# A change to a kernel

A Trainium2 kernel in raw Bass. Each change is traced through the code before it is run; then its result is given, and at the end why.

## The inputs

From the reference program:

~~~python
D_MODEL = 1024
BATCH = 1
SEQ = 256
DEPTH = 2
N_MEM = 256
HEAD_DIM = 64
ROPE_THETA = 500000.0
ROPE_FRACTION = 4
RMS_EPS = 1e-6
NEG_INF = -1e30
TINY = 1e-20
DSA_HEADS = 8
DSA_IDX_HEADS = 8
DSA_IDX_DIM = 32
DSA_TOPK = 256
DSA_QBLOCK = 128
MOBA_HEADS = 8
MOBA_BLOCK = 256
MOBA_TOPK = 3
MOBA_QBLOCK = 32
NSA_HEADS = 16
NSA_GROUPS = 4
NSA_CMP_LEN = 32
NSA_CMP_STRIDE = 16
NSA_SEL_LEN = 64
NSA_SEL_TOPK = 16
NSA_WINDOW = 512
NSA_QBLOCK = 32
NSA_FORCE = 1e4
MEM_HEADS = 4
MEM_HEAD_DIM = 128
D_FF = ((8 * D_MODEL + 3 * 256 - 1) // (3 * 256)) * 256
AB_SIZES = (DSA_HEADS * HEAD_DIM, HEAD_DIM, HEAD_DIM, DSA_IDX_HEADS * DSA_IDX_DIM, DSA_IDX_DIM, DSA_IDX_HEADS, MOBA_HEADS * HEAD_DIM, MOBA_HEADS * HEAD_DIM, MOBA_HEADS * HEAD_DIM)
AB_WIDTH = sum(AB_SIZES)
AB_MIX_WIDTH = (DSA_HEADS + MOBA_HEADS) * HEAD_DIM
C_SIZES = (NSA_HEADS * HEAD_DIM,) + (NSA_GROUPS * HEAD_DIM,) * 6 + (NSA_HEADS * 3,)
C_WIDTH = sum(C_SIZES)
C_MIX_WIDTH = NSA_HEADS * HEAD_DIM
def setup_inputs(seed=0):
    out = dict(first_inputs(seed))
    for name, value in second_inputs(seed + 1).items():
        if name != "x":
            out[name + "_2"] = value
    return out
def setup_inputs(seed=0):
    import zlib
    import numpy as np
    out = dict(_drawn_inputs(seed))
    spreads = {}
    factors = {'norm_mem': 8.0,
     'norm_mem_src': 8.0,
     'dsa_q_norm': 8.0,
     'dsa_k_norm': 8.0,
     'moba_q_norm': 8.0,
     'moba_k_norm': 6.549,
     'nsa_q_norm': 8.0,
     'nsa_kcmp_norm': 8.0,
     'nsa_ksel_norm': 8.0,
     'nsa_kwin_norm': 8.0,
     'nsa_cmp_pos_k': 8.0,
     'mem_q_norm': 8.0,
     'mem_k_norm': 8.0,
     'norm1_g_2': 3.481,
     'pool_scale_2': 8.0,
     'conv_b_2': 14.545,
     'rg_b_r_2': 44.74,
     'rg_b_i_2': 64.0,
     'norm2_g_2': 12.571,
     'router_group_b_2': 28.091,
     'router_expert_b_2': 44.747,
     'norm_f_g_2': 8.164}
    for name, (base, spread) in spreads.items():
        noise = np.random.default_rng([zlib.crc32(name.encode()), seed]).standard_normal(out[name].shape)
        drawn = base * np.exp(spread * noise) if base else spread * noise
        out[name] = jnp.asarray(drawn.astype(out[name].dtype))
    for name, factor in factors.items():
        out[name] = (out[name] * factor).astype(out[name].dtype)
    return out
~~~

## The kernel

This version passes the check below. Parts that the changes do not touch are left out, as marked.

~~~python
from contextlib import ExitStack
import math
import numpy as np
import concourse.bass as bass
from concourse import mybir
F32 = mybir.dt.float32
F32R = mybir.dt.float32r
I32 = mybir.dt.int32
ALU = mybir.AluOpType
ACT = mybir.ActivationFunctionType
AX = mybir.AxisListType.X
P = 128
T = 256
C = T // P
D = 1024
KC = D // P
# ... lines 17 to 24 left out
HEADS_SQUARED = ("a", "bq", "bk", "mk0", "memq0", "memq0b", "keys", "q0", "q1", "mk1", "memq1", "memq1b")
# ... lines 26 to 55 left out
        self.unit, self.units, self.pair, self.last = unit, -(-k // 4), pair, last
        self.end = unit + self.units
        self.done_act, self.done_dve = done_act, done_dve
# ... lines 59 to 61 left out
        self.slabs, self.loads, self.width, self.dmas = [], [], [], []
        self.act = self.dve = 0
        self.turns, self.turn_act, self.turn_dve = 0, [0], [0]
        self.turn_in_scores = set()
        self.items = self.outs = self.emptied = 0
    def product(self, w, width, k=KC, evac="both", first=0, pair=None):
        out = []
        for c0 in range(first, first + width, 512):
            n = min(512, first + width - c0)
            self.act += evac == "both"
            self.dve += 1 if evac == "both" else 2
            pair = (self.slabs[-1].pair + 1 if self.slabs else 0) % 2 if pair is None or out else pair
            last = next((v for v in reversed(self.slabs) if v.pair == pair), None)
            s = Slab(w, c0, n, k, evac, len(self.width), pair, last, self.act, self.dve)
            self.slabs.append(s)
            self.loads.append(s)
            self.width += [min(4, k) * n] * s.units
            self.dmas += [1] * s.units
            out.append(s)
        return out
# ... lines 82 to 105 left out
        batch = self.turns
# ... lines 107 to 109 left out
        run = Run(n, per, self.item(n), self.outs, batch, self.emptied, tiles)
# ... lines 111 to 124 left out
        self.first, self.last = 2, n - 1
class Experts:
    def __init__(self, base):
        self.base, self.end = base, base + 6 * N_RUN
# ... lines 129 to 137 left out
        self.prob, self.masked, self.probt = tiles
        self.n, self.per, self.first, self.outs, self.batch, self.banks = n, per, first, outs, batch, banks
class Branch:
    def __init__(self, q, k, nk, bias, v, out):
        self.q, self.k, self.nk, self.bias, self.v, self.out = q, k, nk, bias, v, out
class Item:
    def __init__(self, branches, scale, weight=None, first=None):
        self.branches, self.scale, self.weight, self.first = branches, scale, weight, first
        self.at = (0, branches[0].nk)
        self.width = branches[0].nk + branches[1].nk
def build(nc, a, out):
    ctx = ExitStack()
    with ctx:
# ... lines 151 to 155 left out
        def flag(name):
            if name not in flags:
                flags[name] = sem(name)
            return flags[name]
# ... lines 160 to 163 left out
        ahi, alo = sb("ahi", [P, KC, T], F32R), sb("alo", [P, KC, T], F32R)
        bhi, blo = sb("bhi", [P, KC, T], F32R), sb("blo", [P, KC, T], F32R)
        z = sb("z", [P, 9216])
        feat = sb("feat", [P, 5120])
# ... lines 168 to 186 left out
        row_scale, half_scale, half_scale2 = (sb(n, [P, C]) for n in ("row_scale", "half_scale", "half_scale2"))
        mem_scale = sb("mem_scale", [P, C])
        q_sum, q_y, q_t, q_u = (sb(n, [P, 2 * C])[:, :] for n in ("q_sum", "q_y", "q_t", "q_u"))
# ... lines 190 to 203 left out
        psum = [ctx.enter_context(nc.psum_tensor(f"bank{i}", [P, 512], F32)) for i in range(8)]
        G, TB, SCB = psum[0:4], psum[4:6], psum[6:8]
# ... lines 206 to 213 left out
        hi_done, lo_done, unit_used = (sem(n) for n in ("hi_done", "lo_done", "unit_used"))
        slab_act, slab_dve = sem("slab_emptied_act"), sem("slab_emptied_dve")
        turned, turn_act, turn_dve = sem("turned"), sem("turn_emptied_act"), sem("turn_emptied_dve")
        scored, item_masked, exped = sem("scored"), sem("item_masked"), sem("exped")
        item_weighed, prob_scaled, pved = sem("item_weighed"), sem("prob_scaled"), sem("pved")
        heads_hi, heads_lo = sem("heads_hi"), sem("heads_lo")
# ... lines 220 to 227 left out
        L = [{}, {}]
# ... lines 229 to 368 left out
        def last_bank(c, n):
            return TB[n] if c else y_bank(N_GRP + 1, n)
        def rows_of(t_, g):
            return t_[:, :, P * (g % 2):P * (g % 2) + P]
        def bank_of(s, c):
# ... lines 374 to 379 stand in the diff
            return SCB[0] if c == 0 else G[2 * (1 - L[1]["vg"][0].pair)]
        def key_blocks(v, half_):
            return v[DH * half_:DH * half_ + DH, 0:P].rearrange("p (b a n) -> p b a n", b=2, a=2)[:, :, half_, :]
        def pair(view, first):
# ... lines 384 to 409 left out
        JOBSM = [pair(ZM, P * i) for i in range(4)]
# ... lines 411 to 421 left out
        def items0():
            out_ = []
            for q0, k0, one_key, bias, v0, dv, chunk in ((2048, 3072, False, causal, BV, DH, 4), (1024, 768, True, dsa_bias, AV, 0, 0)):
                for h in range(8):
                    r = slice(DH * (h % 2), DH * (h % 2) + DH)
                    branches = []
                    for c in range(C):
                        nk = P * (c + 1)
# ... lines 430 to 435 left out
        def items1():
            out_ = []
            for h0 in (0, 2, 8, 10):
                for h, c in [(h0 + i + (4 + (i ^ 1) - i if second else 0), c) for i in range(2) for c in range(C) for second in range(2)]:
                    (jq, half_), g = place1(h), h // 4
                    r = slice(DH * half_, DH * half_ + DH)
                    nk, q = P * (c + 1), 2048 + T * jq + P * c
                    branches = [Branch(feat[r, q:q + P], keys[r, T * (g // 2):T * (g // 2) + nk], nk, causal[:, c, 0:nk],
# ... lines 444 to 449 left out
        def items_mem(l):
            return [Item([Branch(feat[:, T * h + P * c:T * h + P * (c + 1)], memk[l][:, h, :], T, zero[:, :],
                                 [memv[l][:, b, P * h:P * h + P] for b in range(C)],
                                 G[h // 2][:, T * (h % 2) + P * c:T * (h % 2) + P * c + P]) for c in range(C)], P ** -0.5)
                    for h in range(4)]
        mem_q_scale = s_t[:, 48:56].rearrange("p (c h) -> p c h", c=C)
        mem_bias = s_u[:, 48:56].rearrange("p (h c) -> p h c", c=C)
        mem_max = s_y[:, 48:56].rearrange("p (h c) -> p h c", c=C)
# ... lines 458 to 466 left out
        def _(sp):
# ... lines 468 to 495 left out
            def load_slab(s):
                for i in range(s.units):
                    u, nk, part = s.unit + i, min(4, s.k), s.order[i]
# ... lines 499 to 598 left out
        def _(pool):
# ... lines 600 to 614 left out
                                        base=P * c - (CMP_LEN - 1), pattern=[[-CMP_STRIDE, 1]], channel_multiplier=1))
            for t in range(16):
                ins = pool.memset(numbers[:, t:t + 1], 1.0 / (t + 1))
            ins.then_inc(flag("masks_ready"), 1)
# ... lines 619 to 625 stand in the diff
                    step(pool.tensor_tensor(q_t, q_y, q_y, ALU.mult))
                    step(pool.tensor_tensor(q_u, q_t, q_sum, ALU.mult))
                    step(pool.tensor_scalar(q_u, q_u, 1.5, None, ALU.add))
# ... lines 629 to 637 stand in the diff
                    for n in range(2):
                        nk = it.branches[n].nk
                        pn = p_[:, it.at[n]:it.at[n] + nk]
                        inv = item_inv[:, 2 * t + n:2 * t + n + 1]
                        if it.weight is None:
                            ins = pool.tensor_tensor(pn, pn, inv.broadcast_to([P, nk]), ALU.mult)
                        else:
                            ins = pool.tensor_scalar(pn, pn, inv, it.weight[:, n:n + 1], ALU.mult, ALU.mult)
                    ins.then_inc(prob_scaled, 1)
# ... lines 647 to 670 left out
            pool.wait_ge(slab_act, L[0]["in"][1].done_act)
            pool.wait_ge(slab_dve, L[0]["in"][1].done_dve)
# ... lines 673 to 679 left out
            ins.then_inc(flag("qk_ready0"), 1)
            for n, v, first, g in ((1, vq, 20, N_BQ), (2, vk, 36, N_BK)):
                pool.wait_ge(flag("head_scales"), n + 1)
                norm_heads(v, first, [(v, g)]).then_inc(flag("qk_ready0"), 1)
# ... lines 684 to 690 stand in the diff
            pool.memset(KCT, 0.0)
            pool.memset(POST_GROUP, 0.0).then_inc(flag("cmp_cleared"), 1)
            pool.wait_ge(flag("keys_normed"), 1)
            keys_ = ((heads(Z1, KSEL, 4, DH), N_KS), (heads(Z1, KWIN, 4, DH), N_KW))
            for v, g in keys_:
                ins = pool.tensor_tensor(v, v, gains[:, g, :].unsqueeze(1).unsqueeze(1).broadcast_to([P, C, 4, DH]), ALU.mult)
# ... lines 697 to 700 left out
            for n, last in ((0, L[1]["q0turn"] + 2), (1, L[1]["q1turn2"] + 1)):
                pool.wait_ge(flag("q_plain1"), n + 1)
                pool.wait_ge(turned, last)
                rope(heads(Z1, NQ + 512 * n, 8, DH), ROPET1).then_inc(flag("q_roped1"), 1)
# ... lines 705 to 711 stand in the diff
            pool.wait_ge(turn_act, plan.turn_act[N["uturn"] + 6])
            for g, w in enumerate(POOL_WINDOWS):
                p_, src, span = POOLT[:, g, :], UPT[:, g, :], 1
                cur = src
                while span < w:
                    nxt = pool_sum[0] if cur is not pool_sum[0] else pool_sum[1]
# ... lines 718 to 729 left out
            pool.wait_ge(slab_dve, N["out"][0].done_dve)
# ... lines 731 to 777 left out
        def _(act):
            step = Chain(act, act_step)
            at = [0]
# ... lines 781 to 795 left out
            def product(slabs, dst, src=bank_of, scale=True, ahead=2):
                for s in slabs:
                    split_to(s.end + ahead)
                    if s.evac == "both":
                        act.wait_ge(unit_used, s.end)
                        act.activation(dst(s, 0), src(s, 0), ACT.Copy, scale=row_scale[:, 0:1] if scale is True else scale
                                       ).then_inc(slab_act, 1)
            def to_t(base, batches, gain, dst):
                for b in batches:
                    act.wait_ge(turned, base + b + 1)
                    bank = turn_bank(base + b)
                    for n in range(2):
                        k = 2 * b + n
                        ins = act.activation(dst[:, k, :], bank[:, T * n:T * n + T], ACT.Copy,
                                             scale=gain(k) if callable(gain) else gain)
                    ins.then_inc(turn_act, 1)
            def squares(src, tag, scratch=2048, first=0):
                for c in range(C):
                    ins = act.activation(z[:, scratch + D * c:scratch + D * c + D], src[:, c, :], ACT.Square,
                                         accum_out=sumsq[:, first + c:first + c + 1])
# ... lines 816 to 825 left out
            def attention(items, run, banks, apart=False, between=None):
                n, per = run.n, run.per
                def exp_item(i):
                    it, g = items[i], run.first + i
# ... lines 830 to 832 left out
                    for m in range(2):
                        a_, b_ = it.at[m], it.at[m] + it.branches[m].nk
                        ins = act.activation(run.prob[g % 4][:, a_:b_], run.masked[g % 2][:, a_:b_], ACT.Exp, scale=-1.0,
                                             bias=item_min[:, 2 * i + m:2 * i + m + 1],
                                             accum_out=item_sum[:, 2 * i + m:2 * i + m + 1])
                    ins.then_inc(exped, 1)
                for t in range(0, n + 8, 2):
                    if t >= 8 and (t - 6) % per == 0:
                        k = banks[(t - 6) // per - 1]
                        act.wait_ge(pved, run.outs + t - 6)
                        act.activation(head_rows(k, apart)[0], G[k][:, :].rearrange("p (k t) -> p k t", k=2),
                                       ACT.Copy).then_inc(heads_hi, 1)
                    if t < n:
                        exp_item(t)
                    if 0 <= t - 4 < n:
                        i = t - 3
                        act.wait_ge(turned, run.batch + i + 1)
                        if i >= 2:
                            act.wait_ge(pved, run.outs + i - 1)
                        w = items[i].width
                        act.activation(run.probt[1][:, 0:w], TB[(run.batch + i) % 2][:, 0:w], ACT.Copy).then_inc(turn_act, 1)
# ... lines 854 to 856 left out
                        between(t)
            def mem_attention(run, banks):
                for t in range(8):
                    if t < 4:
# ... lines 861 to 867 stand in the diff
                    i = t - 3
                    if 0 <= i < 4 and i % 2:
                        act.wait_ge(turned, run.batch + i + 1)
                        if i >= 2:
                            act.wait_ge(pved, run.outs + i - 1)
                        act.activation(run.probt[1], TB[(run.batch + i) % 2][:, :], ACT.Copy).then_inc(turn_act, 1)
                    if t >= 5 and t % 2:
                        k = banks[(t - 5) // 2]
                        act.wait_ge(pved, run.outs + t - 3)
                        act.activation(ahi[:, 2 * k:2 * k + 2, :], G[k][:, :].rearrange("p (k t) -> p k t", k=2),
                                       ACT.Copy).then_inc(heads_hi, 1)
            def ff_up_out(b, j, static=True):
                for c in range(C):
                    if c == 0:
                        act.wait_ge(unit_used, ff_gu_unit(j))
                        if not static or ff_n(j) >= 1:
                            act.wait_ge(ff_silu, ff_n(j))
                    act.activation(silu[:, c, 0, :], up_bank(b, j, c)[:, 0:FB], ACT.Tanh, scale=half_scale[:, c:c + 1]).then_inc(ff_tanh, 1)
            def ff_hidden(j, dst=FHI):
                act.wait_ge(ff_turned, ff_n(j) + 1)
                act.activation(dst, SCB[0][:, :].rearrange("p (f t) -> p f t", f=2), ACT.Copy).then_inc(ff_hi, 1)
# ... lines 889 to 998 left out
            for l in range(2):
# ... lines 1000 to 1006 left out
                if l == 0:
# ... lines 1008 to 1039 left out
                    def relu(i):
                        g, nk = s["index"] + i, P * (i // 8 + 1)
# ... lines 1042 to 1065 left out
                else:
# ... lines 1067 to 1108 left out
                    def compressed(t):
# ... lines 1110 to 1115 left out
                        if t == 12:
                            v = M[1]["v"]
                            act.wait_ge(unit_used, v.end)
                            act.activation(memv[1][:, 0, :], bank_of(v, 0), ACT.Copy, scale=mem_scale[:, 0:1]).then_inc(slab_act, 1)
# ... lines 1120 to 1122 left out
                act.wait_ge(slab_dve, M[l]["kv"][-1].done_dve)
                act.activation(zv(4944, 512), memk_rows[l], ACT.Square).then_inc(flag("heads_squared"), 1)
# ... lines 1125 to 1130 left out
                act.wait_ge(slab_dve, s["out"][-1].done_dve)
                squares(x, f"memq{l}")
                zm = lambda s_, c: ZM[:, c, s_.c0:s_.c0 + 256]
                product(s["mq"][0:1], zm, scale=1.0)
                for b in range(2):
                    act.wait_ge(turned, M[l]["kturn"] + 2)
                    act.activation(memo[:, 2048 * l + 512 * b:2048 * l + 512 * b + 512],
# ... lines 1138 to 1152 stand in the diff
                to_t(s["fturn"], range(2), gain_of(G_FFN[l]), bhi)
                product(s["mo"][1:2], None)
                to_t(s["fturn"], range(2, 4), gain_of(G_FFN[l]), bhi)
                act.wait_ge(slab_dve, s["mo"][-1].done_dve)
                squares(x, f"ffn{l}")
                split_to(at[0] + 1)
                act.wait_ge(flag("rows_scaled"), ROWS_SCALED.index(f"ffn{l}") + 1)
# ... lines 1160 to 1165 left out
            act.wait_ge(flag("rows_scaled"), ROWS_SCALED.index("mix2") + 1)
            for n in range(5):
                product(N["in"][n:n + 1], lambda s_, c: ZA[:, n, c, :])
                if n == 3:
                    act.wait_ge(flag("minus_abs_lambda"), 1)
                    act.activation(LAM[:, 1, :], LAM[:, 1, :], ACT.Exp).then_inc(flag("exp_lambda"), 1)
# ... lines 1172 to 1175 left out
            for k in range(8):
# ... lines 1177 to 1184 left out
                bank = TB[(N["gturn"] + k) % 2]
# ... lines 1186 to 1225 left out
            for n in range(2):
                for c in range(C):
                    act.wait_ge(slab_dve, N["out"][n].done_dve - 1 + c)
                    part = zv(2048, D)[:, c, 512 * n:512 * n + 512]
# ... lines 1230 to 1241 left out
            for n in range(2):
                for c in range(C):
                    act.wait_ge(scatter_added, 4 * N_GRP + 2 * n + c + 1)
                    part = zv(2048, D)[:, c, 512 * n:512 * n + 512]
# ... lines 1246 to 1248 left out
            act.wait_ge(flag("rows_scaled"), ROWS_SCALED.index("final") + 1)
            for n in range(2):
                half = XN[:, 0, 512 * n:512 * n + 512]
                act.activation(half, half, ACT.Copy, scale=row_scale[:, 0:1]).then_inc(flag("out_ready0"), 1)
        @block.vector
        def _(dve):
            step = Chain(dve, dve_step)
            at = [0]
            def lo(u, slot, n):
                dve.wait_ge(hi_done, u + 1)
                dve.tensor_tensor(wlo[slot][:, 0:n], raw[slot][:, 0:n], whi[slot][:, 0:n].bitcast(F32),
                                  ALU.subtract).then_inc(lo_done, 1)
            def split_to(end):
# ... lines 1262 to 1268 stand in the diff
                    dve.wait_ge(hi_done, u + 1)
                ins = dve.tensor_tensor(wlo[u % RING][:, half], raw[u % RING][:, half], whi[u % RING][:, half].bitcast(F32), ALU.subtract)
# ... lines 1271 to 1276 stand in the diff
                                  ALU.subtract).then_inc(lo_done, 1)
            def product(slabs, dst, src=bank_of, scale=True, ahead=2):
                for s in slabs:
                    split_to(s.end + ahead)
                    dve.wait_ge(unit_used, s.end)
                    if s.evac == "both":
                        if scale is None:
                            dve.tensor_copy(dst(s, 1), src(s, 1)).then_inc(slab_dve, 1)
                        else:
                            dve.tensor_scalar(dst(s, 1), src(s, 1), (row_scale if scale is True else scale)[:, 1:2], None,
                                              ALU.mult).then_inc(slab_dve, 1)
                    else:
                        for c in range(C):
                            if dst is None:
                                xs = x[:, c, s.c0:s.c0 + s.width]
                                dve.tensor_tensor(xs, xs, bank_of(s, c), ALU.add).then_inc(slab_dve, 1)
                            else:
                                dst(s, c)
                if slabs[-1].evac == "dve":
                    dve.wait_ge(slab_dve, slabs[-1].done_dve)
# ... lines 1297 to 1335 left out
            def to_t(base, batches, gain, hi_, dst):
                for b in batches:
                    dve.wait_ge(turn_act, plan.turn_act[base + b + 1])
                    bank = turn_bank(base + b)
# ... lines 1340 to 1345 left out
            def turns(base, n, dst):
                for b in range(n):
                    dve.wait_ge(turned, base + b + 1)
                    dve.tensor_copy(dst(b), turn_bank(base + b)[:, :]).then_inc(turn_dve, 1)
                dve.wait_ge(turn_dve, plan.turn_dve[base + n])
# ... lines 1351 to 1377 left out
            def attention(items, run, banks, apart=False, between=None, ahead=None, late=None):
                n, per = run.n, run.per
                def mask_item(i):
                    it, g = items[i], run.first + i
# ... lines 1382 to 1384 left out
                    for m, b_ in enumerate(it.branches):
                        s_ = slice(it.at[m], it.at[m] + b_.nk)
# ... lines 1387 to 1393 left out
                for t in range(0, n + 10, 2):
                    if t < n:
                        mask_item(t)
                    if t >= 10 and (t - 8) % per == 0:
# ... lines 1398 to 1401 left out
                        dve.tensor_tensor(lo_, G[k][:, :].rearrange("p (k t) -> p k t", k=2), hi_.bitcast(F32),
                                          ALU.subtract).then_inc(heads_lo, 1)
# ... lines 1404 to 1407 left out
                    if 0 <= t - 4 < n:
                        i = t - 4
                        dve.wait_ge(turned, run.batch + i + 1)
                        if i >= 2:
                            dve.wait_ge(pved, run.outs + i - 1)
                        w = items[i].width
                        dve.tensor_copy(run.probt[0][:, 0:w], TB[(run.batch + i) % 2][:, 0:w]).then_inc(turn_dve, 1)
# ... lines 1415 to 1418 left out
                        if 0 <= i < n:
                            weigh_item(i)
                    if between and not apart:
                        between(t)
# ... lines 1423 to 1433 stand in the diff
            def mem_attention(l, run, second_turn, banks):
                def weigh(i):
                    dve.wait_ge(exped, run.first + i + 1)
# ... lines 1437 to 1478 stand in the diff
                    dve.wait_ge(ff_tanh, 2 * n + c + 1)
                    if c == 0 and (not static or n >= 1):
                        dve.wait_ge(ff_turned, n)
                    gate, up, t1 = up_bank(b, j, c)[:, 0:FB], up_bank(b, j, c)[:, FB:2 * FB], silu[:, c, 1, :]
# ... lines 1483 to 1487 left out
            def ff_hidden(b, j, hi_=FHI, dst=FLO):
                dve.wait_ge(ff_hi, b.start + j + 1)
                dve.tensor_tensor(dst, SCB[0][:, :].rearrange("p (f t) -> p f t", f=2), hi_.bitcast(F32),
                                  ALU.subtract).then_inc(ff_lo, 1)
# ... lines 1492 to 1652 left out
            for l in range(2):
                s = L[l]
                row_scales(f"mix{l}")
                if l == 0:
# ... lines 1657 to 1684 left out
                    def logit(i):
                        c, h, g = i // 8, i % 8, s["index"] + i
                        nk = P * (c + 1)
# ... lines 1688 to 1695 left out
                    def best_keys(t):
                        c, part = t // 4, t % 4
                        nk = P * (c + 1)
# ... lines 1699 to 1735 left out
                else:
# ... lines 1737 to 1805 left out
                    def compressed(t):
# ... lines 1807 to 1812 left out
                        if t == 13:
                            v = M[1]["v"]
                            dve.wait_ge(unit_used, v.end)
                            dve.tensor_scalar(memv[1][:, 1, :], bank_of(v, 1), mem_scale[:, 1:2], None, ALU.mult).then_inc(slab_dve, 1)
                        if t == 34:
                            split_to(M[1]["v"].end + 2)
                    def second_turn(t):
# ... lines 1820 to 1832 left out
                to_t(s["mturn"], range(2), gain_of(G_MEM[l]), bhi, blo)
                product(s["out"][1:2], None)
                split_to(s["mq"][0].end + 1)
                to_t(s["mturn"], range(2, 4), gain_of(G_MEM[l]), bhi, blo)
                split_to(s["mq"][0].end + 2)
# ... lines 1838 to 1846 stand in the diff
                product(s["mo"][0:1], None)
                to_t(s["fturn"], range(2), gain_of(G_FFN[l]), bhi, blo)
                product(s["mo"][1:2], None, ahead=1)
                split_to(s["mo"][1].end + 2)
                to_t(s["fturn"], range(2, 4), gain_of(G_FFN[l]), bhi, blo)
# ... lines 1852 to 2084 left out
        def _(pe):
# ... lines 2086 to 2089 left out
            def unit_ready(u):
                pe.wait_ge(lo_done, u + 1)
            def banks_emptied(s):
                if s.last:
                    pe.wait_ge(slab_act, s.last.done_act)
                    pe.wait_ge(slab_dve, s.last.done_dve)
            def half_group(s, n, lhi, llo, upper=None):
# ... lines 2097 to 2099 left out
                if n % 4 == 0:
                    unit_ready(s.unit + i)
                slot = (s.unit + i) % RING
                for k in (2 * h, 2 * h + 1):
                    kk, w = 4 * s.order[i] + k, slice(s.width * k, s.width * k + s.width)
                    rows_hi_, rows_lo_ = upper if upper and kk >= 4 else (lhi, llo)
                    ins = mm3(bank_of(s, c), rows_hi_[:, kk, P * c:P * c + P], rows_lo_[:, kk, P * c:P * c + P],
# ... lines 2107 to 2113 stand in the diff
                    for i in range(s.units):
                        u, nk = s.unit + i, min(4, s.k)
                        unit_ready(u) if u else pe.wait_ge(flag("first_lo"), 1)
                        if left is not None:
                            emptied(left + 2 * i + 1)
                        if ready:
                            ready(i)
                        wh, wl = (w[u % RING][:, 0:nk * s.width].rearrange("p (k n) -> p k n", k=nk) for w in (whi, wlo))
                        for c in range(C):
                            if between:
                                between(group)
                            group += 1
                            for k in range(nk):
                                kk = 4 * s.order[i] + k
                                if u == 0 and (c, k) == (0, 2):
                                    unit_ready(u)
                                if left is not None and (c, k) == (0, 2):
                                    emptied(left + 2 * i + 2)
                                if halfway and k == 2:
                                    halfway(group - 1)
# ... lines 2134 to 2148 stand in the diff
                            w = slice(s.width * k, s.width * k + s.width)
                            ins = mm3(bank_of(s, c), lhi[:, k, P * c:P * c + P], llo[:, k, P * c:P * c + P],
                                      whi[slot][:, w], wlo[slot][:, w], k == 0, k == s.k - 1)
                ins.then_inc(unit_used, 1)
            def turn_free(n):
                if n >= 2:
                    if plan.turn_act[n - 1]:
                        pe.wait_ge(turn_act, plan.turn_act[n - 1])
                    if plan.turn_dve[n - 1]:
                        pe.wait_ge(turn_dve, plan.turn_dve[n - 1])
                return turn_bank(n)
            def emptied(n):
                pe.wait_ge(turn_act, plan.turn_act[n]) if plan.turn_act[n] else None
                pe.wait_ge(turn_dve, plan.turn_dve[n]) if plan.turn_dve[n] else None
            def to_t(base, nk, src):
                for b in range(nk // 2):
                    bank = turn_free(base + b)
# ... lines 2166 to 2168 left out
                    ins.then_inc(turned, 1)
                emptied(base + nk // 2)
            def half_t(base, part, src, sem_, count):
                pe.wait_ge(sem_, count)
                for b in (2 * part, 2 * part + 1):
                    bank = turn_free(base + b)
# ... lines 2175 to 2178 left out
            def turns(base, jobs, drain=True):
                for b in range(len(jobs) // 2):
                    bank = turn_free(base + b)
                    for n in range(2):
                        for c in range(C):
                            ins = pe.transpose(bank[:, T * n + P * c:T * n + P * c + P], jobs[2 * b + n](c), ident[:, :])
                    ins.then_inc(turned, 1)
                if drain:
                    emptied(base + len(jobs) // 2)
            def attention(items, run, between=None, outs_free=None, behind=None):
                n = run.n
                def turn_item(i):
                    pe.wait_ge(prob_scaled, run.outs + i + 1)
                    bank = turn_free(run.batch + i)
# ... lines 2193 to 2195 left out
                for t in range(0, n + 6, 2):
                    if t < n:
                        g = run.first + t
                        pe.wait_ge(item_masked, g) if t else pe.wait_ge(exped, g)
                        for m in range(2):
                            for i in (t, t + 1):
                                it = items[i]
                                b_ = it.branches[m]
# ... lines 2204 to 2210 left out
                    if 0 <= t - 6 < n:
# ... lines 2212 to 2218 left out
                        for m in range(2):
                            blocks_ = len(items[two[0]].branches[m].v)
                            for b in range(blocks_):
                                for i in two:
                                    it = items[i]
                                    b_ = it.branches[m]
                                    a_ = it.at[m] + P * b
                                    ins = pe.matmul(b_.out, b_.v[b], run.probt[i % 2][:, a_:a_ + P], start=b == 0 and not it.first,
                                                    stop=b == blocks_ - 1 and (m == 1 or not it.first))
                                    if m == 1 and b == blocks_ - 1:
                                        ins.then_inc(pved, 1)
                    if 0 <= t - 4 < n:
                        turn_item(t - 3)
# ... lines 2232 to 2250 stand in the diff
                        bank = turn_free(run.batch + i)
                        for b in range(4):
                            ins = pe.transpose(bank[:, P * b:P * b + P], run.prob[i][:, P * b:P * b + P], ident[:, :])
                        ins.then_inc(turned, 1)
                    if 0 <= t - 4 < 4:
                        i = t - 4
                        emptied(run.batch + i + 1)
# ... lines 2258 to 2261 left out
                        ins.then_inc(pved, 1)
# ... lines 2263 to 2354 left out
            for l in range(2):
# ... lines 2356 to 2420 left out
                else:
                    def keys_between(group):
# ... lines 2423 to 2426 left out
                        if group == 9:
                            turns(s["cmpkvturn"], JOBSC, drain=False)
                            bank = turn_free(s["posturn"])
# ... lines 2430 to 2453 left out
                    def vg_between(group):
                        if group == 0:
                            pe.wait_ge(flag("cmp_k_ready"), 1)
                            bank = turn_free(s["kcturn"])
# ... lines 2458 to 2480 left out
                    def compressed(t):
# ... lines 2482 to 2484 left out
                        if t in (2, 4):
# ... lines 2486 to 2488 left out
                            bank = turn_free(s["cmpturn"] + c)
# ... lines 2490 to 2494 left out
                    def out_half(n):
                        if n % 4 == 0:
                            pe.wait_ge(heads_lo, s["heads"].banks + 2 + n // 2)
                        half_group(s["out"][0], n, ahi, alo)
                    def values_out(t):
                        if t == 22:
                            pe.wait_ge(slab_act, M[1]["v"].done_act)
                            pe.wait_ge(slab_dve, M[1]["v"].done_dve)
# ... lines 2503 to 2510 left out
                def mq_between(group):
                    if group == 1:
                        half_t(s["mturn"], 1, xsrc, slab_dve, s["out"][1].done_dve)
                    if group == 3:
                        pe.wait_ge(flag("mem_k_normed"), l + 1)
                        turns(M[l]["kturn"], [lambda c, h=h: memk_rows[l][:, c, P * h:P * h + P] for h in range(4)], drain=False)
                    if group == 6:
# ... lines 2518 to 2524 stand in the diff
                two_banks(s["mo"][0], ahi, alo, lambda: pe.wait_ge(heads_lo, s["mheads"].banks + 2))
                product(s["mo"][1:2], ahi, alo, between=lambda group:
                        half_t(s["fturn"], 0, xsrc, slab_dve, s["mo"][0].done_dve) if group == 1 else None)
                s["ff"].left = s["fturn"]
                emptied(s["fturn"] + 2)
                following = N["hturn"] if l else L[1]["hturn"]
                blocks(s["ff"], lambda: half_t(s["fturn"], 1, xsrc, slab_dve, s["mo"][1].done_dve),
                       lambda: half_t(following, 0, xsrc, flag(f"ff_added{l}"), 1))
            def slab_turns(n):
                s_ = N["in"][n]
                pe.wait_ge(slab_act, s_.done_act)
                pe.wait_ge(slab_dve, s_.done_dve)
                turns(N["uturn"] + 2 * n, [lambda c, k=k: ZA[:, n, c, P * k:P * k + P] for k in range(4)], drain=False)
# ... lines 2538 to 2543 left out
            def gate_matmuls(k):
                pe.wait_ge(flag("convolved"), k + 1)
                bank = turn_free(N["gturn"] + k)
# ... lines 2547 to 2557 left out
            def pooled_between(group):
                if group == 4:
                    pe.wait_ge(flag("pooled"), 1)
                    for b in range(2):
                        bank = turn_free(N["yturn"] + b)
# ... lines 2563 to 2734 left out
~~~

## The check

Each version is built for the chip and then run in the instruction-level simulator with its race detector on. The run must end, and the outputs must be finite and agree with the reference within bounds. A version can fail by a data race, a semaphore race, a deadlock, NaN or inf, wrong values, a read of memory that it has not written, or a refusal by the build. The simulator fills memory that was never written with NaN and refuses most reads of bytes that still belong to an earlier tile.

## Change 1, to the kernel above

~~~diff
--- before.py
+++ after.py
@@ -374,6 +374,8 @@
             return G[2 * s.pair + c][:, 0:s.width]
         def turn_bank(n):
             return (SCB if n in plan.turn_in_scores else TB)[n % 2]
+        def mem_score_bank(run, i):
+            return SCB[(run.first + i) % 2] if i < 2 else G[i]
         def gain_of(g):
             return lambda k: cols[:, 0, 8 * g + k:8 * g + k + 1]
         def cmp_bank(c):
@@ -619,7 +621,6 @@
             def mem_q_scales(l):
                 by_token = lambda v: v.rearrange("p (c h) -> p c h", c=C)
                 pool.wait_ge(flag("heads_squared"), HEADS_SQUARED.index(f"memq{l}b") + 1)
-                step(pool.tensor_tensor(by_token(q_sum), by_token(q_sum), half_scale2[:, :].unsqueeze(2).broadcast_to([P, C, 2]), ALU.mult))
                 step(pool.tensor_scalar(q_sum, q_sum, -0.5 / P, -0.5 * EPS, ALU.mult, ALU.add))
                 step(pool.tensor_scalar(q_y.bitcast(I32), q_sum.bitcast(I32), -0.5, SEED, ALU.mult, ALU.add))
                 for _ in range(3):
@@ -629,9 +630,9 @@
                     step(pool.tensor_tensor(q_y, q_y, q_u, ALU.mult))
                 pool.tensor_tensor(mem_q_scale[:, :, 2:4], by_token(q_y), half_scale[:, :].unsqueeze(2).broadcast_to([P, C, 2]),
                                    ALU.mult).then_inc(flag("mem_q_scaled"), 1)
-            def scale_probs(items, run, first=0):
+            def scale_probs(items, run, only=None):
                 for t, it in enumerate(items):
-                    if t < first:
+                    if only is not None and t != only:
                         continue
                     p_ = run.prob[(run.first + t) % 4]
                     pool.wait_ge(item_weighed, run.outs + t + 1)
@@ -684,7 +685,7 @@
                 pool.wait_ge(flag("qk_ready0"), n + 1)
             scale_probs(items0(), L[0]["heads"])
             mem_q_scales(0)
-            scale_probs(items_mem(0), L[0]["mheads"], 2)
+            scale_probs(items_mem(0), L[0]["mheads"], 1)
             pool.wait_ge(flag("rows_scaled"), ROWS_SCALED.index("mix1") + 1)
             pool.memset(VBLK, 0.0)
             pool.memset(HID, 0.0)
@@ -705,7 +706,7 @@
                 pool.wait_ge(flag("q_roped1"), n + 1)
             scale_probs(items1(), L[1]["heads"])
             mem_q_scales(1)
-            scale_probs(items_mem(1), L[1]["mheads"], 2)
+            scale_probs(items_mem(1), L[1]["mheads"], 1)
             pool.wait_ge(pved, L[1]["mheads"].outs + 4)
             pool.memset(GATEW, 0.0).then_inc(flag("gate_weights_zeroed"), 1)
             pool.wait_ge(turned, N["uturn"] + 10)
@@ -861,7 +862,7 @@
                         g = run.first + t
                         act.wait_ge(item_masked, g + 1)
                         for m in range(2):
-                            ins = act.activation(run.prob[t][:, T * m:T * m + T], SCB[g % 2][:, T * m:T * m + T], ACT.Exp,
+                            ins = act.activation(run.prob[t][:, T * m:T * m + T], mem_score_bank(run, t)[:, T * m:T * m + T], ACT.Exp,
                                                  scale=mem_q_scale[:, m, t:t + 1], bias=mem_bias[:, t, m:m + 1],
                                                  accum_out=item_sum[:, 2 * t + m:2 * t + m + 1])
                         ins.then_inc(exped, 1)
@@ -1138,15 +1139,16 @@
                                    TB[(M[l]["kturn"] + b) % 2][:, :], ACT.Copy).then_inc(turn_act, 1)
                 head_squares([(heads(ZM, 0, 2, P), heads(zv(2048, 512), 0, 2, P))], s["mq"][0:1], f"memq{l}")
                 split_to(s["mo"][0].end)
-                act.wait_ge(unit_used, s["mq"][1].end)
-                for c, rows_ in enumerate((bank_of(s["mq"][1], 0), zm(s["mq"][1], 1))):
+                act.wait_ge(flag("mem_queries_row0"), l + 1)
+                for c in range(C):
                     if c:
-                        act.wait_ge(slab_dve, s["mq"][1].done_dve)
+                        act.activation(zm(s["mq"][1], 0), bank_of(s["mq"][1], 0), ACT.Copy).then_inc(slab_act, 1)
+                        act.wait_ge(unit_used, s["mq"][1].end)
+                    rows_ = bank_of(s["mq"][1], c)
                     for h in range(2):
                         ins = act.activation(zv(2048, 512)[:, c, 256 + P * h:256 + P * h + P], rows_[:, P * h:P * h + P],
-                                             ACT.Square, accum_out=q_sum[:, 2 * c + h:2 * c + h + 1])
+                                             ACT.Square, scale=row_scale[:, c:c + 1], accum_out=q_sum[:, 2 * c + h:2 * c + h + 1])
                 ins.then_inc(flag("heads_squared"), 1)
-                act.activation(zm(s["mq"][1], 0), bank_of(s["mq"][1], 0), ACT.Copy).then_inc(slab_act, 1)
                 mem_attention(s["mheads"], (0, 1))
                 split_to(s["mo"][-1].end)
                 product(s["mo"][0:1], None)
@@ -1262,7 +1264,7 @@
                 while at[0] < min(end, E.base):
                     lo(at[0], at[0] % RING, plan.width[at[0]])
                     at[0] += 1
-            def half_lo(part):
+            def half_lo(part, left_done=None):
                 u = at[0]
                 half = slice(UNIT // 2 * part, UNIT // 2 * part + UNIT // 2)
                 if part == 0:
@@ -1271,6 +1273,8 @@
                 if part:
                     ins.then_inc(lo_done, 1)
                     at[0] += 1
+                elif left_done:
+                    ins.then_inc(left_done, 1)
             def expert_lo(u):
                 dve.wait_ge(hi_done, u + 1)
                 dve.tensor_tensor(wlo[u % RING][:, :], RAW[plan.raw_slot(u)], whi[u % RING][:, :].bitcast(F32),
@@ -1423,11 +1427,12 @@
                         between(t + 1)
                     if late:
                         late(t)
-            def mem_q_norm(l, n):
+            def mem_q_norm(l, n, before_roots):
                 dve.wait_ge(flag("heads_squared"), HEADS_SQUARED.index(f"memq{l}") + 1)
                 ss = s_mean[:, 0:2 * C].rearrange("p (c h) -> p c h", c=C)
                 step(dve.tensor_reduce(ss, heads(zv(2048, 512), 256 * n, 2, P), AX, ALU.add))
                 step(dve.tensor_tensor(ss, ss, half_scale2[:, :].unsqueeze(2).broadcast_to([P, C, 2]), ALU.mult))
+                before_roots()
                 rsqrt(2 * C, P)
                 step(dve.tensor_tensor(mem_q_scale[:, :, 2 * n:2 * n + 2], s_y[:, 0:2 * C].rearrange("p (c h) -> p c h", c=C),
                                        half_scale[:, :].unsqueeze(2).broadcast_to([P, C, 2]), ALU.mult))
@@ -1437,42 +1442,47 @@
                     dve.reciprocal(item_inv[:, 2 * i:2 * i + 2], item_sum[:, 2 * i:2 * i + 2]).then_inc(item_weighed, 1)
                 def scale_item(i):
                     dve.wait_ge(item_weighed, run.outs + i + 1)
+                    if i == 2:
+                        dve.wait_ge(prob_scaled, run.outs + 2)
                     for m in range(2):
                         pm = run.prob[i][:, T * m:T * m + T]
                         ins = dve.tensor_tensor(pm, pm, item_inv[:, 2 * i + m:2 * i + m + 1].broadcast_to([P, T]), ALU.mult)
                     ins.then_inc(prob_scaled, 1)
-                for t in range(8):
-                    if t < 4:
-                        g = run.first + t
-                        dve.wait_ge(scored, g + 1)
-                        step(dve.tensor_reduce(mem_max[:, t, :], SCB[g % 2][:, :].rearrange("p (c n) -> p c n", c=C), AX, ALU.max))
-                        if t == 2:
-                            weigh(1)
-                            scale_item(1)
-                            dve.wait_ge(flag("mem_q_scaled"), l + 1)
-                        dve.scalar_tensor_tensor(out=mem_bias[:, t, :], in0=mem_max[:, t, :], scalar=-1.0, in1=mem_q_scale[:, :, t],
-                                                 op0=ALU.mult, op1=ALU.mult).then_inc(item_masked, 1)
-                    if t == 0:
-                        dve.wait_ge(turned, second_turn + 1)
-                        dve.tensor_copy(feat[:, 512:1024], turn_bank(second_turn)[:, :]).then_inc(turn_dve, 1)
-                    if t == 1:
-                        weigh(0)
-                        scale_item(0)
-                    if 3 <= t < 5:
-                        weigh(t - 1)
-                    i = t - 3
-                    if 0 <= i < 4 and i % 2 == 0:
-                        dve.wait_ge(turned, run.batch + i + 1)
-                        if i >= 2:
-                            dve.wait_ge(pved, run.outs + i - 1)
-                        dve.tensor_copy(run.probt[0], TB[(run.batch + i) % 2][:, :]).then_inc(turn_dve, 1)
-                    if t in (4, 5):
-                        half_lo(t - 4)
-                    if t >= 5 and t % 2:
-                        k = banks[(t - 5) // 2]
-                        dve.wait_ge(heads_hi, run.banks + (t - 5) // 2 + 1)
-                        dve.tensor_tensor(alo[:, 2 * k:2 * k + 2, :], G[k][:, :].rearrange("p (k t) -> p k t", k=2),
-                                          ahi[:, 2 * k:2 * k + 2, :].bitcast(F32), ALU.subtract).then_inc(heads_lo, 1)
+                def peak(t):
+                    dve.wait_ge(scored, run.first + t + 1)
+                    step(dve.tensor_reduce(mem_max[:, t, :], mem_score_bank(run, t)[:, :].rearrange("p (c n) -> p c n", c=C), AX, ALU.max))
+                    if t == 2:
+                        dve.wait_ge(flag("mem_q_scaled"), l + 1)
+                    dve.scalar_tensor_tensor(out=mem_bias[:, t, :], in0=mem_max[:, t, :], scalar=-1.0, in1=mem_q_scale[:, :, t],
+                                             op0=ALU.mult, op1=ALU.mult).then_inc(item_masked, 1)
+                def turned_prob(i):
+                    dve.wait_ge(turned, run.batch + i + 1)
+                    if i >= 2:
+                        dve.wait_ge(pved, run.outs + i - 1)
+                    dve.tensor_copy(run.probt[0], TB[(run.batch + i) % 2][:, :]).then_inc(turn_dve, 1)
+                def heads_out(n):
+                    k = banks[n]
+                    dve.wait_ge(heads_hi, run.banks + n + 1)
+                    dve.tensor_tensor(alo[:, 2 * k:2 * k + 2, :], G[k][:, :].rearrange("p (k t) -> p k t", k=2),
+                                      ahi[:, 2 * k:2 * k + 2, :].bitcast(F32), ALU.subtract).then_inc(heads_lo, 1)
+                peak(0)
+                peak(1)
+                dve.wait_ge(turned, second_turn + 1)
+                dve.tensor_copy(feat[:, 512:1024], turn_bank(second_turn)[:, :]).then_inc(turn_dve, 1)
+                weigh(0)
+                scale_item(0)
+                weigh(1)
+                peak(2)
+                peak(3)
+                turned_prob(0)
+                for i in (2, 3):
+                    weigh(i)
+                    scale_item(i)
+                turned_prob(2)
+                half_lo(0, flag("mem_out_left_lo"))
+                heads_out(0)
+                half_lo(1)
+                heads_out(1)
             def ff_silu_(b, j, static=True):
                 n = b.start + j
                 for c in range(C):
@@ -1838,9 +1848,10 @@
                 row_scales(f"memq{l}")
                 zm = lambda s_, c: ZM[:, c, s_.c0:s_.c0 + 256]
                 product(s["mq"][0:1], zm, scale=None)
-                mem_q_norm(l, 0)
-                dve.wait_ge(turned, s["mqturn"] + 1)
-                dve.tensor_copy(feat[:, 0:512], turn_bank(s["mqturn"])[:, :]).then_inc(turn_dve, 1)
+                def first_queries():
+                    dve.wait_ge(turned, s["mqturn"] + 1)
+                    dve.tensor_copy(feat[:, 0:512], turn_bank(s["mqturn"])[:, :]).then_inc(turn_dve, 1)
+                mem_q_norm(l, 0, first_queries)
                 product(s["mq"][1:2], zm, scale=None, ahead=0)
                 mem_attention(l, s["mheads"], s["mqturn"] + 1, (0, 1))
                 split_to(s["mo"][-1].end)
@@ -2107,7 +2118,7 @@
                               whi[slot][:, w], wlo[slot][:, w], 4 * i + k == 0, 4 * i + k == s.k - 1)
                 if n % 4 == 3:
                     ins.then_inc(unit_used, 1)
-            def product(slabs, lhi, llo, between=None, left=None, ready=None, halfway=None, upper=None):
+            def product(slabs, lhi, llo, between=None, left=None, ready=None, halfway=None, upper=None, first_rows=None):
                 group = 0
                 for s in slabs:
                     banks_emptied(s)
@@ -2134,15 +2145,18 @@
                                 rows_hi_, rows_lo_ = upper if upper and kk >= 4 else (lhi, llo)
                                 ins = mm3(bank_of(s, c), rows_hi_[:, kk, P * c:P * c + P], rows_lo_[:, kk, P * c:P * c + P],
                                           wh[:, k, :], wl[:, k, :], i + k == 0, 4 * i + k == s.k - 1)
+                            if first_rows and c == 0 and s is slabs[-1] and i == s.units - 1:
+                                ins.then_inc(first_rows, 1)
                         ins.then_inc(unit_used, 1)
             def two_banks(s, lhi, llo, second):
                 before = s.last
                 pe.wait_ge(slab_act, before.done_act)
                 pe.wait_ge(slab_dve, before.done_dve)
-                unit_ready(s.unit)
+                pe.wait_ge(flag("mem_out_left_lo"), 1 + (s is not L[0]["mo"][0]))
                 slot = s.unit % RING
                 for h in range(2):
                     if h:
+                        unit_ready(s.unit)
                         second()
                     for c in range(C):
                         for k in (2 * h, 2 * h + 1):
@@ -2232,19 +2246,21 @@
                     if behind:
                         behind(t)
             def mem_attention(items, run, s_):
-                for t in range(8):
-                    if t < 4:
-                        it, g = items[t], run.first + t
-                        if t % 2 == 0:
-                            emptied(s_["mqturn"] + 1 + t // 2)
-                        pe.wait_ge(exped, g - 1)
-                        for m, b_ in enumerate(it.branches):
-                            ins = pe.matmul(SCB[g % 2][:, it.at[m]:it.at[m] + b_.nk], b_.q, b_.k, start=True, stop=True)
-                        ins.then_inc(scored, 1)
-                    if t == 1:
-                        pe.wait_ge(slab_act, s_["mq"][1].done_act)
-                        pe.wait_ge(slab_dve, s_["mq"][1].done_dve)
-                        turns(s_["mqturn"] + 1, JOBSM[2:4], drain=False)
+                def score_item(i):
+                    it, bank = items[i], mem_score_bank(run, i)
+                    for m, b_ in enumerate(it.branches):
+                        ins = pe.matmul(bank[:, it.at[m]:it.at[m] + b_.nk], b_.q, b_.k, start=True, stop=True)
+                    ins.then_inc(scored, 1)
+                emptied(s_["mqturn"] + 1)
+                pe.wait_ge(exped, run.first)
+                for i in (0, 1):
+                    score_item(i)
+                pe.wait_ge(slab_act, s_["mq"][1].done_act)
+                pe.wait_ge(slab_dve, s_["mq"][1].done_dve)
+                turns(s_["mqturn"] + 1, JOBSM[2:4])
+                for i in (2, 3):
+                    score_item(i)
+                for t in range(3, 8):
                     if 0 <= t - 3 < 4:
                         i = t - 3
                         pe.wait_ge(prob_scaled, run.outs + i + 1)
@@ -2518,7 +2534,7 @@
                         pe.wait_ge(slab_act, s["mq"][0].done_act)
                         pe.wait_ge(slab_dve, s["mq"][0].done_dve)
                         turns(s["mqturn"], JOBSM[0:2], drain=False)
-                product(s["mq"], bhi, blo, left=s["mturn"], between=mq_between)
+                product(s["mq"], bhi, blo, left=s["mturn"], between=mq_between, first_rows=flag("mem_queries_row0"))
                 emptied(M[l]["kturn"] + 2)
                 mem_attention(items_mem(l), s["mheads"], s)
                 pe.wait_ge(heads_lo, s["mheads"].banks + 1)
~~~

### Trace

1. The diff in order.
 - `mem_score_bank`: items 0,1 in SCB, items 2,3 in G[2], G[3].
 - Pool: `mem_q_scales` loses the `half_scale2` step; `scale_probs` handles item 1 only (was 2 and 3).
 - ACT: exp reads the new bank. The squares of `mq[1]` start at flag `mem_queries_row0`, read PSUM for both rows, take `row_scale`, and the slab copy moves between the rows.
 - DVE: `half_lo` may raise a flag; `mem_q_norm` gets a callback; `mem_attention` is unrolled.
 - PE: `product` raises `first_rows`; `two_banks` waits on `mem_out_left_lo`; all four scores come before the loop with the transposes of `run.prob`.

2. Can ACT start row 0 too early? `mq` has two slabs of two units, so groups 0-3 and 4-7. `first_rows` fires at `s is slabs[-1] and i == s.units - 1` with c=0, which is group 6, the last contraction part of row 0. The increment sits on the last matmul, so row 0's bank is complete. The flag rises once per layer, and ACT waits `l + 1`. Group 7 writes the c=1 bank, a different one.

3. Is `row_scale` written before ACT reads it? DVE runs `row_scales(f"memq{l}")`, then `product(s["mq"][0:1], ...)`. PE at group 6 waits for `slab_dve` of `mq[0]` before the flagged matmul. The order DVE to PE to ACT therefore exists.

4. Does dropping `half_scale2` keep the values? The pool sum was the raw squares times `half_scale2`; it is now squares of `row_scale * q`. These agree if `half_scale2` is the square of `row_scale`. Its definition is left out, so no finding rests on it.

5. Do G[2], G[3] collide with slabs? `mo[0]` starts while G[1] can still hold heads, so it uses pair 1; by alternation `mq[0]` is pair 1 and `mq[1]` pair 0, i.e. G[0] and G[1]. PE waits for both done counts of `mq[1]` before items 2,3, so `mq[0]`'s banks are empty too. `mo[0]` later writes G[2], G[3] after the transposes of items 2,3, each behind `prob_scaled`, hence behind exp. Closed.

6. Row 1 of `mq[1]` in detail. The old code was `rows_ = zm(s["mq"][1], 1)` after `act.wait_ge(slab_dve, s["mq"][1].done_dve)`: ACT read SBUF, after DVE's copy. The new sequence for c=1 is: Copy of row 0 with `slab_act` +1, then `act.wait_ge(unit_used, s["mq"][1].end)`, then two Squares with `rows_ = bank_of(s["mq"][1], c)`, i.e. G[1] columns 0:128 and 128:256. The `slab_dve` wait went with the old block.

7. Who else touches G[1] then? DVE's `product(s["mq"][1:2], zm, scale=None, ahead=0)` does `dve.wait_ge(unit_used, s.end)` and `dve.tensor_copy(dst(s, 1), src(s, 1))`, reading G[1] columns 0:256 over all 128 partitions. Does anything hold ACT behind it or DVE behind ACT? ACT's last wait is `unit_used`, the same value DVE waits for. DVE's earlier `heads_squared` wait is for `memq{l}`, raised before ACT's row 0 work. Neither engine waits for the other between its `unit_used` wait and its read. When both are queued, both reads start at PE's increment. The Trainium skill's PSUM page says two engines on one bank and quadrant at once is a `PSUM_COLLISION`, with ScalarE-read against VectorE-read measured as colliding too. Here all four quadrants are shared. The pair is unordered in both layers.

8. Can PE overwrite G[1] under the ACT read? `slab_act` is now raised before the row 1 squares. G[1] is next written by PV of item 2, which needs `prob_scaled` of item 2, hence ACT's exp 2, later on ACT's in-order queue. Closed for overwriting; the collision with the DVE read remains.

9. Deadlock in the new order? PE: `emptied(mqturn+1)` needs DVE's `first_queries`, which runs inside `mem_q_norm` after group 6's transpose; units to `mq[0].end + 2` are already split. Scores 0,1 feed `peak(0)`, `peak(1)`. PE then needs `mq[1]` done, which ACT and DVE raise earlier. Turn `mqturn+1` is copied by DVE after `peak(1)`; scores 2,3 follow. `mem_q_scaled` comes from pool before its item 1 work. No cycle.

10. `prob_scaled` has two producers: DVE item 0 gives +1; pool item 1 waits for `item_weighed` outs+2, issued by DVE after item 0's scaling, giving +2; DVE item 2 waits `outs + 2`, giving +3; item 3 gives +4. Each value has one producer.

11. Middle and last trips: `turned_prob(0)` waits batch+1; `turned_prob(2)` waits batch+3 and `pved` outs+1, so `probt[0]` is free after item 0's PV at t=4. `heads_out(0)` and `heads_out(1)` wait `heads_hi` +1 and +2.

12. `mem_out_left_lo`: DVE raises it on the left half (k=0,1) of `mo[0]`'s unit; PE waits 1 for layer 0 and 2 for layer 1, reads k=0,1 with h=0, and calls `unit_ready` before h=1. Closed.

13. Weighing: the schedule, counts and bank reuse hold. The new ACT read of G[1] is paired with DVE's copy of the same bank by the same `unit_used` value and nothing else. It recurs in both layers, and is the first fault the printed lines support. The remaining uncertainty is whether the checker counts two reads of one bank as a conflict, plus the unseen `half_scale2`. The forecast is a PSUM bank conflict between ACT and DVE.

Verdict before the run: it fails with a data race (chance of passing: 32 in 100).

### Result

The version failed with a data race.

~~~text
PsumBankConflict: PSUM bank conflict (core 0): DVE READ(bank1) and the earlier Activation READ(bank1) both use PSUM bank 1, partitions 0-31, and nothing orders them: the earlier instruction is Activation instruction #165 and engine DVE is only synchronized with Activation instructions through #159.
Prior Instruction I-1540 : ACT Activation out=[dt.float32@t_z_set+2944:[[9216, 128], [1, 128]], dt.float32@t_q_sum_set+3:[[4, 128], [1, 1]]] in=[dt.float32@bank1_set+128:[[512, 128], [1, 128]], 0, dt.float32@t_row_scale_set+1:[[2, 128], [1, 1]], 0] func=ActivationFunctionType.Square  update:S[heads_squared]++1
Current Instruction I-3530 : DVE TensorCopy wait:S[unit_used]>=24 out=[dt.float32@t_z_set+768:[[9216, 128], [1, 256]]] in=[dt.float32@bank1_set:[[512, 128], [1, 256]]]  update:S[slab_emptied_dve]++1
~~~

## Trying a fix

Steps 6 and 7 found this fault: Activation #165 is the row 1 `Square` at `bank1_set+128`, and I-3530 is DVE's `tensor_copy`, waiting only for `unit_used` 24. ACT must wait for that copy's `slab_dve`; DVE waiting for ACT would delay row 1's transposable copy.

~~~diff
--- before.py
+++ after.py
@@ -1144,5 +1144,5 @@
                     if c:
                         act.activation(zm(s["mq"][1], 0), bank_of(s["mq"][1], 0), ACT.Copy).then_inc(slab_act, 1)
-                        act.wait_ge(unit_used, s["mq"][1].end)
+                        act.wait_ge(slab_dve, s["mq"][1].done_dve)
                     rows_ = bank_of(s["mq"][1], c)
                     for h in range(2):
~~~

DVE's counted copy follows its own `unit_used` wait, so the new ACT wait orders both PE's last write and DVE's read of bank 1 before the squares, in both layers. Row 0 keeps its early start. DVE needs only earlier ACT work to reach that copy, so no cycle appears. The remaining risk is a fault hidden later: scores in G[2] and G[3], the split lo flag, or the left-out `half_scale2` definition. A pass is likely. Chance of passing: 83 in 100.

The patched version passed the check.

The run confirms that the wait on `s["mq"][1].done_dve` cures the fault in both layers; the patched version was not run on a chip. ACT's row 1 squares now follow DVE's copy, so their overlap with it is given up, while row 0's early start, the PSUM source and the `row_scale` factor stay. Reading `zm(s["mq"][1], 1)` behind the same wait would also keep the two engines apart.

## Why change 1 failed

The rule comes from the message: two accesses to one PSUM bank and the same partitions by different engines, with nothing ordering them, are a conflict, reads included. In the kernel before the change, ACT read row 1 from `zm(s["mq"][1], 1)` in SBUF, behind the wait on DVE's copy, so its source kept it off the bank, and that wait put it after the copy.

A chip would be harmed when the reads overlap: the measured collisions of ScalarE and VectorE reads mostly return wrong data. This kernel's overlap on a chip is not run.

The trace in hindsight. Steps 6 and 7 decided it, and both hold. The result settles step 13's doubt: the checker does count two reads of one bank. It also confirms, for the layer that the message names, step 5's inference that `mq[1]` lies in pair 0.

Step 4 rested on the left-out definition of `half_scale2`; the patched version passes with the pool step still removed, so the values stay within bounds. It also keeps the bank choice of step 5 and the counters and flags of steps 8 to 12, which the simulator accepts.

To carry over. When a change moves an engine's read from an SBUF copy back to the PSUM bank and drops the wait on the copying engine, check that this read is ordered against the copy itself, since two engines reading one bank and quadrant at the same time also collide.
